# A change to a kernel

A Trainium2 kernel in raw Bass. Each change is traced through the code before it is run; then its result is given, and at the end why.

## The inputs

From the reference program:

~~~python
D_MODEL = 1024
BATCH = 1
SEQ = 256
DEPTH = 1
DEC_BATCH = 1
DEC_SEQ = 64
PAST_LEN = 256
CHUNK = 64
EPS = 1e-6
GDN_HEADS = 4
GDN_DK = 128
GDN_DV = 128
CONV_W = 4
GDN_QK = GDN_HEADS * GDN_DK
GDN_VW = GDN_HEADS * GDN_DV
CONV_DIM = 2 * GDN_QK + GDN_VW
MLA_HEADS = 4
Q_RANK = 384
KV_RANK = 256
NOPE_DIM = 128
ROPE_DIM = 64
V_DIM = 128
QK_DIM = NOPE_DIM + ROPE_DIM
ROPE_THETA = 10000.0
Q_BLOCK = 128
MIX_WIDTH = GDN_VW + MLA_HEADS * V_DIM
IN_WIDTH = CONV_DIM + GDN_VW + 2 * GDN_HEADS + Q_RANK + KV_RANK + ROPE_DIM
N_MEM = 256
MEM_HEADS = 4
MEM_HEAD_DIM = 128
N_EXPERTS = 32
TOP_K = 4
D_FF = D_MODEL
SWIGLU_ALPHA = 1.702
SWIGLU_LIMIT = 7.0
MOE_BLOCK = 128
kernel_name = 'hybrid_gdn_mla_memxattn_moe_stream_step'
F32 = jnp.float32
~~~

The reference program's inputs, by name, type and shape:

~~~text
x_prompt: float32 [1, 256, 1024]
x_sample: float32 [1, 64, 1024]
cache_kv_latent: float32 [1, 1, 256, 256]
cache_k_rope: float32 [1, 1, 256, 64]
state_gdn: float32 [1, 1, 4, 128, 128]
state_conv: float32 [1, 1, 3, 1536]
cache_mem_k: float32 [1, 1, 256, 4, 128]
cache_mem_v: float32 [1, 1, 256, 4, 128]
mem_prompt: float32 [1, 256, 1024]
norm_mix: float32 [1, 1024]
w_in: float32 [1, 1024, 2760]
conv_w: float32 [1, 4, 1536]
a_log: float32 [1, 4]
dt_bias: float32 [1, 4]
gdn_norm: float32 [1, 128]
q_a_norm: float32 [1, 384]
w_qb: float32 [1, 384, 768]
kv_a_norm: float32 [1, 256]
w_kvb: float32 [1, 256, 1024]
q_norm: float32 [1, 192]
k_nope_norm: float32 [1, 128]
k_rope_norm: float32 [1, 64]
w_out: float32 [1, 1024, 1024]
norm_mem: float32 [1, 1024]
mem_norm: float32 [1, 1024]
w_mq: float32 [1, 1024, 512]
w_mk: float32 [1, 1024, 512]
w_mv: float32 [1, 1024, 512]
mq_norm: float32 [1, 128]
mk_norm: float32 [1, 128]
w_mo: float32 [1, 512, 1024]
norm_ffn: float32 [1, 1024]
w_router: float32 [1, 1024, 32]
b_router: float32 [1, 32]
w_gu: float32 [1, 32, 1024, 2048]
b_gu: float32 [1, 32, 2048]
w_down: float32 [1, 32, 1024, 1024]
b_down: float32 [1, 32, 1024]
~~~

## The kernel

This version passes the check below. Parts that the changes do not touch are left out, as marked.

~~~python
from contextlib import ExitStack
import numpy as np
import concourse.bass as bass
from concourse import mybir
F32 = mybir.dt.float32
BF16 = mybir.dt.bfloat16
I32 = mybir.dt.int32
ALU = mybir.AluOpType
ACT = mybir.ActivationFunctionType
AX = mybir.AxisListType.X
P = 128
D = 1024
KD = D // P
SEQ, DEC, PAST = 256, 64, 256
T = SEQ + DEC
TB = (T + P - 1) // P
# ... lines 17 to 29 left out
E, TOPK, FF = 32, 4, 1024
# ... lines 31 to 56 left out
    half = ROPE // 2
# ... lines 58 to 70 left out
def trunk_kernel(nc, x_prompt, x_sample, cache_kv_latent, cache_k_rope, state_gdn, state_conv, cache_mem_k,
# ... lines 72 to 76 left out
    with ctx:
# ... lines 78 to 80 left out
        def sem(name):
            if name not in sems:
                sems[name] = ctx.enter_context(nc.semaphore(name))
            return sems[name]
        ONCE = {
            "tensor": ["ab_tr", "gcum_mm", "gbc_mm", "qm_mm", "rank_mm", "cnt_mm", "gt_tr", "start_mm",
                       "list_mm"],
            "scalar": ["bexp_ready", "egc_ready", "kpe_ev", "gt_ev"],
# ... lines 89 to 94 left out
        def at(name):
            engine = next(engine for engine in ONCE if name in ONCE[engine])
            return sem(engine + "_events"), ONCE[engine].index(name) + 1
# ... lines 98 to 101 left out
        V, KV = VK[:, 0:8192], VK[:, 8192:12288]
        KT = KV[:, 2816:4096]
        RH = sb("small_weights", 6912)
        R, HM = RH[:, 0:4352], RH[:, 4352:6912]
        X = sb("x", TB * D)
# ... lines 107 to 111 left out
        PS = [ctx.enter_context(nc.psum_tensor(f"bank{i}", [P, 512], F32)) for i in range(8)]
# ... lines 113 to 152 left out
        x3 = X[:, :].rearrange("p (b d) -> p b d", b=TB)
# ... lines 154 to 167 left out
        GROUPS = [(0, 4), (4, 8), (8, 10)]
# ... lines 169 to 173 left out
        MT, KQ = units(3840, W), units(4480, W)
        TT2 = W[:, 5120:6400].rearrange("p (n a i) -> p n a i", n=NU2, a=2)
        pinv = units(6400, W)
        wT = W[:, 7040:8320].rearrange("p (s n i) -> p s n i", s=2, n=NU2)
        squares_junk = XS[:, 1536:2304]
        rope_tmp = XS[:, 2304:2816]
        vtok = XS[:, 0:1280].rearrange("p (n d) -> p n d", n=NU2)
        vnew = XS[:, 1280:1536].rearrange("p (u d) -> p u d", u=2)
        ebc = XS[:, 1536:2816].rearrange("p (s n i) -> p s n i", s=2, n=NU2)
        g2, decT, decB = units(3912, V), units(5192, V), units(5832, V)
        cqT = V[:, 2608:3568].rearrange("p (k t) -> p k t", k=3)
        latT = HM[:, 1280:2432].rearrange("p (k t) -> p k t", k=2)
        kT = W[:, 16512:18816].rearrange("p (h t) -> p h t", h=H)
        vk = W[:, 18816:21376].rearrange("p (b n) -> p b n", b=5)
        qTn = W[:, 21376:22656].rearrange("p (h t) -> p h t", h=H)
        qTr = W[0:ROPE, 22656:23936].rearrange("p (h t) -> p h t", h=H)
        kpeT = W[0:ROPE, 23936:24512]
        gstate = X[:, 0:1024].rearrange("p (s n) -> p s n", s=2)
        qraw = X[:, 1024:1792]
        lat_past = X[:, 1792:2304].rearrange("p (b n) -> p b n", b=2)
        kpe_past = X[:, 2304:2432].rearrange("p (b n) -> p b n", b=2)
        otok = X[:, 2432:2688].rearrange("p (u d) -> p u d", u=2)
        gts, beta, gcum, egc, kds = (SM[:, 200 + NU2 * i:200 + NU2 * (i + 1)] for i in range(5))
        t10a, t10b = SM[:, 250:260], SM[:, 260:270]
        eal = SM[:, 270:274]
        st = SM[:, 344:364]
        ssq = SM[:, 364:376]
        eglast = SM[:, 380:400].rearrange("p (s n) -> p s n", s=2)
        amx = SM[:, 400:402]
        asum = SM[:, 402:404]
        arec = SM[:, 404:406]
        lat_ss = SM[:, 408:417].rearrange("p (n b) -> p n b", n=3)
        lat_junk = [W[:, 22208:22592], W[:, 24320:24576], W[:, 22144:22208]]
        head_ss = SM[:, 432:480].rearrange("p (n h) -> p n h", h=H)
        prob = R[:, 1024:1664].rearrange("p (u n) -> p u n", u=2)
        probT = R[:, 1664:2432].rearrange("p (u n) -> p u n", u=2)
        om = V[:, 6272:7552].rearrange("p (h t) -> p h t", h=H)
        qmT = R[:, 2432:3712].rearrange("p (h t) -> p h t", h=H)
        cs_out = W[0:3, 13312:16384].rearrange("p (s n) -> p s n", s=2)
        wmq_sb = W[:, 0:4096].rearrange("p (k n) -> p k n", k=KD)
        wmo_sb = W[:, 4096:8192].rearrange("p (k n) -> p k n", k=4)
        xT = XS[:, 0:KD * T].rearrange("p (k t) -> p k t", k=KD)
        xsq = R[:, 3712:4352].rearrange("p (u t) -> p u t", u=2)
        qsq = V[:, 0:1280].rearrange("p (h t) -> p h t", h=H)
        qvar = V[:, 1280:2560].rearrange("p (h t) -> p h t", h=H)
        eps2 = R[:, 3712:4032]
# ... lines 220 to 225 stand in the diff
        def fixed(e):
            return [tile_at(TILES * e + t) for t in range(TILES)]
        def turned(i, c):
            return [(ap, name, i * (16 * TURN * TILES // SLOTN) + count)
                    for ap, name, count in (tile_at(TILES * (1 + c) + t) for t in range(TILES))]
        def extra(j):
            return [(slot_sb[t], f"ld_slot{t}", j * 16 + 16 * (TILES * E // SLOTN + 1)) for t in range(TILES)]
        xparts = V[:, 0:4608].bitcast(BF16).rearrange("p (b s d) -> p b s d", b=TB, s=3)
        bdn = V[0:E, 4608:5632]
        wr_sb = V[:, 5632:5888].rearrange("p (k n) -> p k n", k=KD)
        gateT = R[0:E, 1960:2344]
        slotT = R[:, 1024:1024 + TB * P]
        xgT = R[:, 1408:1920].rearrange("p (k t) -> p k t", k=KD)
        gt_sb, sig_sb, up_sb = XS[:, 0:512], XS[:, 512:1024], XS[:, 1024:1536]
        act_sb = XS[:, 1536:2048]
        actT = XS[:, 2048:2560].rearrange("p (k t) -> p k t", k=4)
        y_sb = XS[:, 2560:3072]
        sel = R[0:96, 1920:1952].bitcast(BF16)
        gcur = R[:, 1952:1955]
        gate = KT[:, 0:96].rearrange("p (b e) -> p b e", b=TB)
        rpos = KT[:, 256:355].rearrange("p (b e) -> p b e", b=TB)
        mask = KT[:, 356:452].rearrange("p (b e) -> p b e", b=TB)
        lg = KT[:, 452:560].rearrange("p (b e) -> p b e", b=TB)
        mrep = KT[:, 560:668].rearrange("p (b e) -> p b e", b=TB)
        top8 = KT[:, 668:692].rearrange("p (b e) -> p b e", b=TB)
        rep8 = KT[:, 692:716].rearrange("p (b e) -> p b e", b=TB)
        S = KT[:, 716:908].bitcast(BF16).rearrange("p (b a s) -> p b a s", b=TB, a=2)
        id3 = KT[0:96, 908:925].bitcast(BF16)
        identb = KT[:, 1212:1276].bitcast(BF16)
        cnt, tot, start = KT[0:E, 988:989], KT[0:E, 989:990], KT[0:E, 990:991]
        flags, pos4 = KT[0:E, 992:996], KT[0:E, 996:1000]
        hot = KT[0:E, 1000:1128].rearrange("p (b s) -> p b s", b=XTRA)
        xlist = KT[:, 1128:1200].bitcast(I32)
        ntop = KT[:, 1200:1203]
        gsum = KT[:, 1203:1206]
        def bcast(ap, shape, *axes):
            for a in axes:
                ap = ap.unsqueeze(a)
            return ap.broadcast_to(shape)
        def pieces(f):
            return [(upad[:, f, 0:SEQ], 0, SEQ), (upad[:, f, SEQ + 3:SEQ + 3 + DEC], SEQ, DEC)]
        kraws = [X[:, 1024:1536], W[:, 6400:6912]]
        def half(s):
            return slice(CH * s, CH * s + CH)
        def chunk(c):
            return slice(c * CH, (c + 1) * CH) if c < 4 else slice(SEQ + 3, SEQ + 3 + CH)
# ... lines 272 to 337 left out
        def _(sp):
# ... lines 339 to 344 left out
            load(x3[:, 0:2, :], b_major(x_prompt[0]), "ld_x")
            load(x3[0:DEC, 2, :], x_sample[0], "ld_x")
# ... lines 347 to 397 left out
            load(x3[:, 0:2, :], b_major(x_prompt[0]), "ld_x")
            load(x3[0:DEC, 2, :], x_sample[0], "ld_x")
# ... lines 400 to 423 left out
            load(bdn, b_down[0], "ld_wr")
# ... lines 425 to 431 left out
            def refill(n, i):
                sp.wait_ge(sem("tile_used"), i * (TURN * TILES) + (n - SLOTN + 1))
                dst, name, _ = tile_at(n)
                sp.dma_start(dst, tile_rows(bass.ds(i * TURN + n // TILES, 1), n % TILES, False)).then_inc(sem(name), 16)
            with sp.Fori(0, (E - 2) // TURN) as i:
                for n in range(SLOTN, SLOTN + TURN * TILES):
                    refill(n, i)
            for n in range(SLOTN + (E - 2) // TURN * TURN * TILES, E * TILES):
# ... lines 440 to 444 left out
            def store_rows(b):
                rows = P if b < 2 else DEC
                dst = yp[0][b * P:b * P + rows, :] if b < 2 else ys[0]
                sp.dma_start(dst, x3[0:rows, b, :]).then_inc(sem("st_out"), 16)
            for n in range(2 * TB):
# ... lines 450 to 453 left out
                sp.dma_start(dst[:, c:c + 512], x3[0:rows, b, c:c + 512]).then_inc(sem("st_out"), 16)
            with sp.If(n_extra > 0):
                with sp.Fori(0, n_extra) as j:
# ... lines 457 to 467 left out
        def _(pool):
# ... lines 469 to 489 left out
            for b in range(TB):
                pool.wait_ge(sem("x3_sq"), b + 1)
                v = ssq[:, 8 + b:9 + b]
                pool.tensor_scalar(v, v, 1.0 / D, EPS, ALU.mult, ALU.add).then_inc(sem("x3_rstd"), 1)
# ... lines 494 to 496 left out
        def _(act):
# ... lines 498 to 512 left out
            for b in range(TB):
                if b:
                    act.wait_ge(sem("row_sq"), b)
                squares(x3, b, b, x_junk, "row_sq")
# ... lines 517 to 562 left out
            def evacuate(pos):
# ... lines 564 to 575 left out
                elif kind == "vt":
                    n0, n1 = GROUPS[i]
                    m = run(vtok[:, n0:n1, :], src[:, 0:P * (n1 - n0)].rearrange("p (n d) -> p n d", d=HD))
# ... lines 579 to 634 left out
            def keys_by_token(g):
                n0, n1 = GROUPS[g]
                act.wait_ge(sem("kt_mm"), g + 1)
                run(ktok[:, n0:n1, :], PS[PB[g]][:, 0:P * (n1 - n0)].rearrange("p (n d) -> p n d", d=HD)).then_inc(sem("kt_ev"), 1)
            def first_transposed(g):
                n0, n1 = GROUPS[g]
                act.wait_ge(sem("t0_tr"), g + 1)
                run(TT2[:, n0:n1, 0, :], PS[PB[g]][:, 0:CH * (n1 - n0)].rearrange("p (n i) -> p n i", i=CH))\
                    .then_inc(sem("kt_ev"), 1)
            def level_product(l, g):
                n0, n1 = GROUPS[g]
# ... lines 646 to 648 left out
                run(pinv[:, n0:n1, :], PS[PB[g]][:, 0:CH * (n1 - n0)].rearrange("p (n i) -> p n i", i=CH)).then_inc(sem("p_ev"), 1)
            def state_weights(g):
                n0, n1 = GROUPS[g]
                act.wait_ge(sem("w_mm"), g + 1)
                for s, banks in enumerate((PB, QB)):
                    m = run(wT[:, s, n0:n1, :], PS[banks[g]][:, 0:CH * (n1 - n0)].rearrange("p (n i) -> p n i", i=CH))
# ... lines 655 to 826 left out
            def square_rows(b):
                act.wait_ge(sem("x3_add"), 2 * b + 2)
                act.activation(xs3[:, b, :], x3[:, b, :], ACT.Square, accum_out=ssq[:, 8 + b:9 + b]).then_inc(sem("x3_sq"), 1)
# ... lines 830 to 860 left out
            run(gateT, PS[3][0:E, 0:384]).then_inc(mark("gt_ev"), 1)
            def sigmoid(it):
                act.wait_ge(sem("gt_ready"), it + 1)
                run(sig_sb, gt_sb, ACT.Sigmoid, scale=ALPHA).then_inc(sem("sig_ready"), 1)
            def copies(it):
                for i in range(2):
                    act.wait_ge(sem("actT_tr"), it * 2 + i + 1)
                    run(actT[:, 2 * i:2 * i + 2, :], PS[2 - 2 * i][:, 0:256].rearrange("p (k t) -> p k t", k=2))\
                        .then_inc(sem("actT_ev"), 1)
                act.wait_ge(sem("tile_used"), it * TILES + TILES)
# ... lines 871 to 873 left out
            with act.Fori(1, E) as it:
                sigmoid(it)
                copies(it)
            act.wait_ge(*at("list_ready"))
            n_extra = act.value_load(xlist[0:1, 2 * LIST:2 * LIST + 1], min_val=0, max_val=LIST - 1)
            with act.If(n_extra > 0):
                with act.Fori(0, n_extra) as j:
# ... lines 881 to 883 left out
        def _(pe):
            def mm(out, lhsT, rhs, start=True, stop=True):
                return pe.matmul(out, lhsT, rhs, start=start, stop=stop)
# ... lines 887 to 933 left out
            def project(pos, k0, k1, between=None):
# ... lines 935 to 949 left out
                if kind == "vt":
                    n0, n1 = GROUPS[i]
                    pe.wait_ge(sem("silu_done"), NU)
                    for n in range(n0, n1):
# ... lines 954 to 1004 left out
            def key_products(g):
                n0, n1 = GROUPS[g]
# ... lines 1007 to 1010 left out
                for n in range(n0, n1):
# ... lines 1012 to 1016 left out
            def keys_by_token(g):
                n0, n1 = GROUPS[g]
# ... lines 1019 to 1023 left out
                for n in range(n0, n1):
# ... lines 1025 to 1027 left out
            def first_transposed(g):
                n0, n1 = GROUPS[g]
                pe.wait_ge(sem("tt0"), g + 1)
                pe.wait_ge(sem("kt_ev"), g + 1)
                for n in range(n0, n1):
# ... lines 1033 to 1035 left out
            def level_product(l, g):
                n0, n1 = GROUPS[g]
# ... lines 1038 to 1042 left out
                for n in range(n0, n1):
# ... lines 1044 to 1046 left out
            def level_update(l, g):
                n0, n1 = GROUPS[g]
# ... lines 1049 to 1051 left out
                for n in range(n0, n1):
# ... lines 1053 to 1057 left out
            def state_weights(g):
                n0, n1 = GROUPS[g]
                pe.wait_ge(*at("kneg_ready"))
                pe.wait_ge(sem("tt_ev"), 3 * (len(LEVELS) - 2) + g + 1)
                for n in range(n0, n1):
# ... lines 1063 to 1291 left out
            def conv_states_and_x(n):
# ... lines 1293 to 1311 left out
                if XT_AT <= n < XT_AT + KD:
# ... lines 1313 to 1319 left out
                    for b in range(TB):
                        rows = P if b < 2 else DEC
                        m = tr(PS[6 + k % 2][:, b * P:b * P + rows], x3[0:rows, b, k * P:(k + 1) * P])
# ... lines 1323 to 1372 left out
            def rows_feature_major(b):
                rows = P if b < 2 else DEC
                for half in range(2):
                    pe.wait_ge(sem("x3_add"), 2 * b + 1 + half)
                    for k in range(4):
                        m = tr(PS[6 + half][:, k * P:k * P + rows], x3[0:rows, b, (4 * half + k) * P:(4 * half + k + 1) * P])
                    m.then_inc(sem("blk_tr"), 1)
            def x_and_mem_out(n):
                if X2_AT <= n < X2_AT + 2 * TB:
                    i = n - X2_AT
                    b, half = i // 2, i % 2
                    rows = P if b < 2 else DEC
                    if i < 2:
                        pe.wait_ge(sem("qm_step"), 4 - i)
                    else:
                        pe.wait_ge(sem("x2_ev"), i - 1)
                    for k in range(4):
                        m = tr(PS[6 + half][0:rows, k * P:(k + 1) * P], xT[:, 4 * half + k, b * P:b * P + rows])
                    m.then_inc(sem("blk_tr"), 1)
                if n in MO_AT:
                    mem_out(*MO_AT[n])
                if n == X3T_AT:
                    rows_feature_major(0)
            pe.wait_ge(sem("ld_vcache"), 16)
            pe.wait_ge(sem("km_ev"), 4)
            pe.wait_ge(sem("mk_ev"), 4)
            attention("mem", mem_units, x_and_mem_out)
            def router(b):
                rows = P if b < 2 else DEC
                pe.wait_ge(sem("x3_ev"), 2 * b + 2)
                for k in range(KD):
                    m = mm(PS[b][0:rows, 0:E], hT[:, k, b * P:b * P + rows], wr_sb[:, k, :], k == 0, k == KD - 1)
                m.then_inc(sem("lg_mm"), 1)
            rows_feature_major(1)
            mem_out_pair()
            pe.wait_ge(*at("wr_ready"))
            router(0)
            router(1)
            rows_feature_major(2)
            router(2)
            def ranks(b, a):
                return mm(PS[3][:, b * E:(b + 1) * E], ustrict if a == b else ones, mask[:, a, :], a == 0, a == b)
            def counts(b):
                return mm(PS[0][0:E, 0:1], mask[:, b, :], ones[:, 0:1], b == 0, b == TB - 1)
            pe.wait_ge(*at("mask01_ready"))
            for b, a in ((0, 0), (1, 0), (1, 1), (2, 0), (2, 1)):
                ranks(b, a)
            for b in range(2):
                counts(b)
            pe.wait_ge(*at("mask_ready"))
            ranks(2, 2).then_inc(mark("rank_mm"), 1)
            counts(2).then_inc(mark("cnt_mm"), 1)
            def gates_by_expert():
                pe.wait_ge(*at("gate_ready"))
# ... lines 1427 to 1443 stand in the diff
            def extra_list():
                pe.wait_ge(*at("hot_ready"))
                for a in range(XTRA):
                    mm(PS[3][0:1, 0:LIST], CO[0:E, C_EV:C_EV + 1], hot[:, a, :], a == 0, a == XTRA - 1)
                for a in range(XTRA):
                    mm(PS[3][0:1, LIST:2 * LIST], CO[0:E, C_EV + 1 + a:C_EV + 2 + a], hot[:, a, :], a == 0, a == XTRA - 1)
                mm(PS[3][0:1, 2 * LIST:2 * LIST + 1], ones[0:E, 0:1], tot).then_inc(mark("list_mm"), 1)
            def between_first(k):
                if k == 1:
# ... lines 1453 to 1466 stand in the diff
                    if len(passes) > 1:
                        pe.wait_ge(sem("parts_ready"), blocks[-1] + 1)
                    for k in range(KD):
                        for b in blocks:
                            for s in range(3):
                                first = b == 0 and s == 0 and (k == 0 or len(passes) == 1)
                                last = b == TB - 1 and s == 2 and (k == KD - 1 or len(passes) == 1)
                                m = mm(PS[4][:, k * SLOTS:(k + 1) * SLOTS], xparts[:, b, s, k * P:(k + 1) * P],
                                       S[:, b, 0, :], first, last)
                m.then_inc(sem("gather_mm"), 1)
                for b in range(TB):
                    m = pe.transpose(PS[5][:, 64 * b:64 * b + 64].bitcast(BF16), S[:, b, :, :].rearrange("p a s -> p (a s)"), identb)
                m.then_inc(sem("slots_tr"), 1)
            def gate_up(it, tiles, before=None, between=None):
                pe.wait_ge(sem("sel_ready"), it + 1)
                for g in range(2):
                    for half in range(2):
                        c = g * FF + half * 512
                        m = mm(PS[g][64 * half:64 * half + 64, :], sel, b3[:, c:c + 512], True, False)
                m.then_inc(sem("bias_mm"), 1)
                def part(k, g):
                    for half in range(2):
                        c = g * FF + half * 512
                        m = mm(PS[g][64 * half:64 * half + 64, :], xgT[:, k, :],
                               tiles[k // 2][0][:, 2 * FF * (k % 2) + c:2 * FF * (k % 2) + c + 512], False, k == KD - 1)
                    return m
                for k in range(KD - 2):
                    if k % 2 == 0:
                        pe.wait_ge(sem(tiles[k // 2][1]), tiles[k // 2][2])
                    part(k, 0)
                    m = part(k, 1)
                    if k % 2:
                        m.then_inc(sem("tile_used"), 1)
                    if before is not None and k in (1, 3, 5):
                        scatter(before, k // 2)
                    if between is not None:
                        between(k)
                pe.wait_ge(sem(tiles[GT - 1][1]), tiles[GT - 1][2])
                for k in (KD - 2, KD - 1):
                    m = part(k, 0)
                m.then_inc(sem("gate_mm"), 1)
                for k in (KD - 2, KD - 1):
                    m = part(k, 1)
                m.then_inc(sem("tile_used"), 1)
                if between is not None:
                    between(KD - 2)
            def down(it, tiles):
                pe.wait_ge(sem("act_ready"), it * 2 + 2)
                for j in range(4):
                    rows = act_sb.rearrange("p (t i) -> p i t", i=4)
                    m = tr(PS[2 - 2 * (j // 2)][:, (j % 2) * P:(j % 2 + 1) * P], rows[:, j, :])
                    if j % 2:
                        m.then_inc(sem("actT_tr"), 1)
                for n in range(2):
                    pe.wait_ge(sem("actT_ev"), it * 2 + 1)
                    pe.wait_ge(sem(tiles[GT + n][1]), tiles[GT + n][2])
                    for k in range(4):
                        if k == 2:
                            pe.wait_ge(sem("actT_ev"), it * 2 + 2)
                        for half in range(2):
                            m = mm(PS[3][64 * half:64 * half + 64, :], actT[:, k, 64 * n:64 * n + 64],
                                   tiles[GT + n][0][:, FF * k + 512 * half:FF * k + 512 * half + 512],
                                   n == 0 and k == 0, n == 1 and k == 3)
                    m.then_inc(sem("tile_used"), 1)
            def scatter(it, b, bank=6, free=None):
                if b == 0:
                    pe.wait_ge(sem("y_ev"), it + 1)
                    pe.wait_ge(sem("slotT_ready"), it + 1)
                pe.wait_ge(sem("acc_done"), it * (2 * TB) + (2 * (b if free is None else free) + 1))
                for half in range(2):
                    part = slice(64 * half, 64 * half + 64)
                    mm(PS[bank + half][:, :], slotT[part, b * P:(b + 1) * P], y_sb[part, :])\
                        .then_inc(sem("scat_mm"), 1)
            pe.wait_ge(sem("x3_part"), 2 * TB)
            gather(0, ((0, 1), (2,)))
# ... lines 1542 to 1548 stand in the diff
            def expert(it, tiles):
                pe.wait_ge(sem("xg_ready"), it + 1)
# ... lines 1551 to 1561 stand in the diff
            n_extra = pe.value_load(xlist[0:1, 2 * LIST:2 * LIST + 1], min_val=0, max_val=LIST - 1)
            with pe.If(n_extra > 0):
                with pe.Fori(0, n_extra) as j:
                    gather(j + (E + 1))
                    pe.wait_ge(sem("xg_ready"), j + (E + 2))
                    gate_up(j + E, extra(j))
                    down(j + E, extra(j))
                    for b in range(TB):
                        scatter(j + E, b)
        @block.vector
        def _(dve):
            steps = [0]
            def link(ins):
                steps[0] += 1
                ins.then_inc(sem("dve_step"), 1)
                dve.wait_ge(sem("dve_step"), steps[0])
            def tt(out, a, b, op):
                return dve.tensor_tensor(out, a, b, op)
            def ts(out, a, s1, s2=None, op0=ALU.mult, op1=None):
                if op1 is None:
                    return dve.tensor_scalar(out, a, s1, None, op0)
                return dve.tensor_scalar(out, a, s1, s2, op0, op1)
            roots = [0]
            def rooted(ins):
                roots[0] += 1
                ins.then_inc(sem("var_ready"), 1)
                dve.wait_ge(sem("root_ready"), roots[0])
            def rstd(dst, sums, n):
                rooted(ts(dst, sums, 1.0 / n, EPS, ALU.mult, ALU.add))
            def head_norm(x, sq, rows, heads, width, gain=None):
                s = st[0:rows, 0:heads]
                link(tt(sq, x, x, ALU.mult))
                link(dve.tensor_reduce(s, sq, AX, ALU.add))
                rstd(s, s, width)
                last = tt(x, x, bcast(s, [rows, heads, width], 2), ALU.mult)
                if gain is not None:
                    link(last)
                    last = tt(x, x, bcast(gain, [rows, heads, width], 1), ALU.mult)
                return last
            scaled = [0]
            def scale_heads(x, rows, width, gain=None):
                n = HEAD_NORMS.index(scaled[0])
                scaled[0] += 1
                heads = x.shape[1]
                s = head_ss[0:rows, n % 12, 0:heads]
                rstd(s, s, width)
                last = tt(x, x, bcast(s, [rows, heads, width], 2), ALU.mult)
# ... lines 1609 to 1612 left out
            def rope(x, c, s, t):
# ... lines 1614 to 1620 left out
                return tt(x2, t[2], t[3], ALU.add)
            dve.memset(x3[DEC:P, 2, :], 0.0).then_inc(sem("xpad"), 1)
# ... lines 1623 to 1627 left out
            for b in range(TB):
                ts(xs3[:, b, :], x3[:, b, :], ssq[:, b:b + 1]).then_inc(sem("row_scaled"), 1)
# ... lines 1630 to 1645 left out
            def convolve(i):
# ... lines 1647 to 1654 left out
                for j in range(1, CW):
                    m = dve.scalar_tensor_tensor(out, upad[:, f, j:j + CU], convw[:, f, 3 + j:4 + j], out, ALU.mult, ALU.add)
# ... lines 1657 to 1667 left out
            def gates_in():
                dve.wait_ge(*at("bexp_ready"))
                dve.wait_ge(sem("ld_gn"), 144)
                for s in range(2):
                    m = tt(by_chunk(t10a[half(s), :]), PS[7][half(s), 0:8 * NC].rearrange("p (c a) -> p c a", c=NC)[:, :, s:H:2],
                           bcast(g_dt[half(s), s:H:2], [CH, NC, 2], 1), ALU.add)
                    link(m)
                dve.scalar_tensor_tensor(t10b, t10a, -1.0, t10a, ALU.mult, ALU.max).then_inc(mark("sp_abs"), 1)
            def gate_values():
                link(ts(beta, beta, 1.0, None, ALU.add))
                dve.reciprocal(beta, beta)
                dve.wait_ge(sem("sp_act"), 2)
                link(dve.scalar_tensor_tensor(gts, t10a, 0.0, t10b, ALU.max, ALU.add))
# ... lines 1681 to 1706 left out
            def key_products(g):
                n0, n1 = GROUPS[g]
                some = [P, n1 - n0, CH]
# ... lines 1710 to 1712 left out
                src = PS[QB[g]][:, 0:P * (n1 - n0)].rearrange("p (n a i) -> p n a i", a=2, i=CH)
                link(tt(MT[:, n0:n1, :], src[:, :, 1, :], decB[:, n0:n1, :], ALU.mult))
                tt(KQ[:, n0:n1, :], src[:, :, 0, :], decT[:, n0:n1, :], ALU.mult).then_inc(sem("kq_ev"), 1)
                link(tt(cmasks[0][:, n0:n1, :], MT[:, n0:n1, :], bcast(lvl_masks[:, 0, :], some, 1), ALU.mult))
                tt(TT2[:, n0:n1, 1, :], bcast(eye2, some, 1), cmasks[0][:, n0:n1, :], ALU.subtract).then_inc(sem("tt0"), 1)
# ... lines 1718 to 1723 left out
            def level_update(l, g):
                n0, n1 = GROUPS[g]
# ... lines 1726 to 1730 left out
                t = TT2[:, n0:n1, :, :].rearrange("p n a i -> p (n a i)")
                tt(t, t, PS[QB[g]][:, 0:P * (n1 - n0)], ALU.subtract).then_inc(sem("tt_ev"), 1)
# ... lines 1733 to 1779 left out
            def scan_b(c):
# ... lines 1781 to 1786 left out
                for h in range(H):
                    g = gstate[:, s, h * P:(h + 1) * P]
                    u, half_ = h // 2, h % 2
                    m = dve.scalar_tensor_tensor(g, g, eglast[:, half_, 2 * c + u:2 * c + u + 1], PS[5 + half_][:, u * P:(u + 1) * P],
                                                 ALU.mult, ALU.add)
# ... lines 1792 to 1860 left out
            def attention(tag, units, scale, after=None):
                for n in range(len(units) + 3):
                    if n < len(units):
# ... lines 1864 to 1868 left out
                        if masked:
                            link(tt(sc[:, nkeys - P:nkeys], sc[:, nkeys - P:nkeys], amask, ALU.add))
# ... lines 1871 to 1890 left out
            def x2_add(k):
                dve.wait_ge(sem("x2_mm"), k + 1)
                tt(xT[:, k, :], xT[:, k, :], PS[k % 2][:, 0:T], ALU.add).then_inc(sem("x2_add"), 1)
# ... lines 1894 to 1911 left out
            dve.memset(x3[DEC:P, 2, :], 0.0).then_inc(sem("xpad"), 1)
# ... lines 1913 to 1917 left out
            ts(eps2, PS[6][:, 0:T], EPS / D, EPS * EPS, ALU.mult, ALU.add).then_inc(mark("eps_ready"), 1)
            dve.wait_ge(*at("eps_ready"))
            for h in range(H):
                dve.wait_ge(sem("x2_ss"), KD + h + 1)
                dve.scalar_tensor_tensor(qvar[:, h, :], PS[(0, 1, 7, 6)[h]][:, 0:T], 1.0 / HD, eps2, ALU.mult, ALU.add)\
# ... lines 1923 to 1927 left out
            def x2_rows(i):
# ... lines 1929 to 1933 left out
                dve.tensor_copy(x3[0:rows, b, 512 * half:512 * half + 512], PS[6 + half][0:rows, :])\
                    .then_inc(sem("x2_ev"), 1)
            def x3_add(i):
# ... lines 1937 to 1940 left out
                xx = x3[0:rows, b, 512 * half:512 * half + 512]
                r0 = 64 * half if b == 2 else 0
                tt(xx, xx, PS[6 + half][r0:r0 + rows, :], ALU.add).then_inc(sem("x3_add"), 1)
            def x3_scale(b):
                dve.wait_ge(sem("x3_rstd"), 2 * b + 2)
                ts(xs3[:, b, :].rearrange("p (m i t) -> p m i t", i=2, t=P), x3[:, b, :].rearrange("p (m t i) -> p m i t", t=P, i=2),
# ... lines 1947 to 1953 left out
            def first_blocks(n):
                if X2_AT <= n < X2_AT + 2 * TB:
                    x2_rows(n - X2_AT)
                if n in MO_AT:
                    b, half = MO_AT[n]
                    x3_add(2 * b + half)
# ... lines 1960 to 1970 left out
            dve.memset(rpos, -1.0)
            dve.memset(KT[0:96, 908:925], 0.0)
            dve.memset(lg[:, :, E:E + 4], BIG)
            dve.memset(rep8[:, :, 4:8], BIG)
            dve.tensor_copy(identb, ident)
            link(dve.memset(xlist, 0))
            dve.tensor_copy(id3[:, 0:E], CO[0:96, C_E3:C_E3 + E])
            x3_add(4)
            x3_rest(1)
            x3_add(5)
            def top_k(b):
                rows = P if b < 2 else DEC
                dve.wait_ge(sem("lg_mm"), b + 1)
                dve.wait_ge(sem("x3_rstd"), 2 * b + 2)
                link(dve.scalar_tensor_tensor(lg[0:rows, b, 0:E], PS[b][0:rows, 0:E], ssq[0:rows, 8 + b:9 + b],
                                              g_router[0:rows, :], ALU.mult, ALU.add))
                link(dve.max(top8[0:rows, b, :], lg[0:rows, b, 0:E]))
                dve.tensor_copy(rep8[0:rows, b, 0:TOPK], top8[0:rows, b, 0:TOPK])
                m = ts(ntop[0:rows, b:b + 1], top8[0:rows, b, 0:1], -1.0)
                link(m)
                link(dve.match_replace(mrep[0:rows, b, :], rep8[0:rows, b, :], lg[0:rows, b, :], NEG))
                link(tt(mask[0:rows, b, :], mrep[0:rows, b, 0:E], lg[0:rows, b, 0:E], ALU.not_equal))
            top_k(0)
            last_part(1)
            top_k(1)
            dve.memset(KT[:, 1205:1206], 0.0).then_inc(mark("mask01_ready"), 1)
            x3_scale(2)
            top_k(2)
            dve.memset(KT[:, 1206:1207], 0.0).then_inc(mark("mask_ready"), 1)
            dve.memset(KT[:, 1207:1208], 0.0).then_inc(mark("top_ready"), 1)
            x3_rest(2)
            dve.wait_ge(*at("rank_mm"))
            r = rpos[:, :, 0:E]
            link(dve.scalar_tensor_tensor(r, PS[3][:, 0:96].rearrange("p (b e) -> p b e", b=TB), 1.0, mask,
                                          ALU.add, ALU.mult))
            link(ts(r, r, 1.0, None, ALU.subtract))
            dve.wait_ge(*at("cnt_mm"))
            link(dve.tensor_copy(cnt, PS[0][0:E, 0:1]))
            link(ts(flags, CO[0:E, C_TH:C_TH + XTRA], cnt, None, ALU.is_lt))
            dve.tensor_reduce(tot, flags, AX, ALU.add).then_inc(mark("tot_ready"), 1)
            def gates():
                dve.wait_ge(sem("gate_exp"), TB)
                link(tt(gate, gate, mask, ALU.mult))
                for b in range(TB):
                    rows = P if b < 2 else DEC
                    link(dve.tensor_reduce(gsum[0:rows, b:b + 1], gate[0:rows, b, :], AX, ALU.add))
# ... lines 2017 to 2029 stand in the diff
                link(ts(pos4, CO[0:E, C_EV + 1:C_EV + 1 + XTRA], start, -1.0, ALU.add, ALU.add))
                sh = [E, XTRA, LIST]
                link(tt(hot, bcast(iota[0:E, 0:LIST], sh, 1), bcast(pos4, sh, 2), ALU.is_equal))
                tt(hot, hot, bcast(flags, sh, 2), ALU.mult).then_inc(mark("hot_ready"), 1)
            def extra_list():
                dve.wait_ge(*at("list_mm"))
                dve.tensor_copy(xlist[0:1, 0:2 * LIST + 1], PS[3][0:1, 0:2 * LIST + 1]).then_inc(mark("list_ready"), 1)
            def slots(e, first):
                sh = [P, TB, 2, SLOTS]
                rank = rpos[:, :, bass.ds(e, 1)]
                io = iota[:, 0:SLOTS] if first is None else iota[:, bass.ds(first, SLOTS)]
                tt(S, bcast(io, sh, 1, 1), bcast(rank, sh, 3), ALU.is_equal).then_inc(sem("slots_ready"), 1)
            def select(e):
                dve.tensor_copy(sel, id3[:, bass.ds(e, 1)].broadcast_to([96, SLOTS])).then_inc(sem("sel_ready"), 1)
            def rows_in(g):
                dve.wait_ge(sem("gather_mm"), g + 1)
                tt(xgT, PS[4][:, :].rearrange("p (k t) -> p k t", k=KD), bcast(c_ffn2, [P, KD, SLOTS], 2), ALU.mult)\
                    .then_inc(sem("xg_ready"), 1)
            def rows_back(g):
                dve.wait_ge(sem("slots_tr"), g + 1)
                dve.tensor_copy(slotT, PS[5][:, 0:TB * 64].bitcast(BF16)).then_inc(sem("slotT_ready"), 1)
            def activations(it):
                dve.wait_ge(sem("gate_mm"), it + 1)
                ts(gt_sb, PS[0][:, :], LIMIT, None, ALU.min).then_inc(sem("gt_ready"), 1)
                dve.wait_ge(sem("tile_used"), it * TILES + GT)
                ts(up_sb, PS[1][:, :], LIMIT, -LIMIT, ALU.min, ALU.max)
                dve.wait_ge(sem("sig_ready"), it + 1)
                tt(sig_sb, gt_sb, sig_sb, ALU.mult).then_inc(sem("act_ready"), 1)
                dve.wait_ge(sem("act_ready"), it * 2 + 1)
                dve.scalar_tensor_tensor(act_sb, up_sb, 1.0, sig_sb, ALU.add, ALU.mult).then_inc(sem("act_ready"), 1)
            def accumulate(it, e, second=6):
                dve.tensor_copy(gcur, gate[:, :, bass.ds(e, 1)].rearrange("p b a -> p (b a)")).then_inc(sem("gcur_ready"), 1)
                dve.wait_ge(sem("gcur_ready"), it + 1)
                for n in range(2 * TB):
                    b, half = n // 2, n % 2
                    rows = P if b < 2 else DEC
                    dve.wait_ge(sem("scat_mm"), it * (2 * TB) + (n + 1))
                    xx = x3[0:rows, b, 512 * half:512 * half + 512]
                    bank = (second if b == 1 else 6) + half
                    dve.scalar_tensor_tensor(xx, PS[bank][0:rows, :], gcur[0:rows, b:b + 1], xx, ALU.mult, ALU.add)\
                        .then_inc(sem("acc_done"), 1)
            slots(0, None)
            select(0)
            last_part(2)
            gates()
            rows_in(0)
# ... lines 2076 to 2097 stand in the diff
            with dve.If(n_extra > 0):
                dve.wait_ge(sem("st_out"), 16 * (2 * TB))
                with dve.Fori(0, n_extra) as j:
                    e = dve.value_load(xlist[0:1, bass.ds(j, 1)], min_val=0, max_val=E - 1)
                    part = dve.value_load(xlist[0:1, bass.ds(j + LIST, 1)], min_val=1, max_val=XTRA)
                    dve.wait_ge(sem("slots_tr"), j + (E + 1))
                    slots(e, part * SLOTS)
                    dve.wait_ge(sem("bias_mm"), j + E)
                    select(e)
                    rows_in(j + (E + 1))
                    rows_back(j + (E + 1))
                    activations(j + E)
                    accumulate(j + E, e)
                    dve.wait_ge(sem("acc_done"), j * (2 * TB) + ((E + 1) * (2 * TB) + 1))
            dve.memset(KT[:, 1210:1211], 0.0).then_inc(mark("y_final"), 1)
_INS = ['x_prompt', 'x_sample', 'cache_kv_latent', 'cache_k_rope', 'state_gdn', 'state_conv', 'cache_mem_k',
        'cache_mem_v', 'mem_prompt', 'norm_mix', 'w_in', 'conv_w', 'a_log', 'dt_bias', 'gdn_norm', 'q_a_norm',
        'w_qb', 'kv_a_norm', 'w_kvb', 'q_norm', 'k_nope_norm', 'k_rope_norm', 'w_out', 'norm_mem', 'mem_norm',
        'w_mq', 'w_mk', 'w_mv', 'mq_norm', 'mk_norm', 'w_mo', 'norm_ffn', 'w_router', 'b_router', 'w_gu', 'b_gu',
        'w_down', 'b_down']
_OUTS = [(1, SEQ, D), (1, DEC, D), (1, 1, SEQ, KV_RANK), (1, 1, SEQ, ROPE), (1, 1, H, HD, HD), (1, 1, 3, CONV_DIM),
         (1, 1, NMEM, H, HD), (1, 1, NMEM, H, HD), (1, 1, DEC, KV_RANK), (1, 1, DEC, ROPE), (1, 1, H, HD, HD),
         (1, 1, 3, CONV_DIM)]
def kernel(**inputs):
    import concourse.bacc as bacc
    from concourse.bass_utils import run_bass_kernel_spmd
    nc = bacc.Bacc("TRN2", target_bir_lowering=False, num_devices=1)
    arrays, args = {}, []
    for name in _INS:
        a = np.ascontiguousarray(inputs[name])
        arrays[f"in_{name}"] = a
        args.append(nc.dram_tensor(f"in_{name}", a.shape, F32, kind="ExternalInput").ap())
    arrays["in_consts"] = constants()
    args.append(nc.dram_tensor("in_consts", (P, C_N), F32, kind="ExternalInput").ap())
    for i, shape in enumerate(_OUTS):
        args.append(nc.dram_tensor(f"out_{i}", shape, F32, kind="ExternalOutput").ap())
    trunk_kernel(nc, *args)
    r = run_bass_kernel_spmd(nc, [arrays], core_ids=[0])
    return tuple(r.results[0][f"out_{i}"] for i in range(len(_OUTS)))
~~~

## The check

Each version is built for the chip and then run in the instruction-level simulator with its race detector on. The run must end, and the outputs must be finite and agree with the reference within bounds. A version can fail by a data race, a semaphore race, a deadlock, NaN or inf, wrong values, a read of memory that it has not written, or a refusal by the build. The simulator fills memory that was never written with NaN and refuses most reads of bytes that still belong to an earlier tile.

## Change 1, to the kernel above

~~~diff
--- before.py
+++ after.py
@@ -220,6 +220,7 @@
         braw = X[0:96, 0:2048]
         b3 = R[0:96, 0:1024].bitcast(BF16)
         GT, TILES, SLOTN, TURN = 4, 6, 8, 4
+        LATE = E - 1 - 2 * TB
         slot_sb = [W[:, 4 * FF * n:4 * FF * (n + 1)] for n in range(6)] + [VK[:, 5888:9984], RH[:, 2816:6912]]
         def tile_at(n):
             return slot_sb[n % SLOTN], f"ld_slot{n % SLOTN}", 16 * (n // SLOTN + 1)
@@ -1427,17 +1428,13 @@
                 for b in range(TB):
                     m = tr(PS[3][0:E, b * P:(b + 1) * P], gate[:, b, :])
                 m.then_inc(mark("gt_tr"), 1)
-            def down_bias(n0, n1):
-                if n0 == 0:
+            def down_bias(n):
+                b, half = n // 2, n % 2
+                rows = P if b < 2 else DEC
+                if n == 0:
                     pe.wait_ge(*at("gt_ev"))
-                    pe.wait_ge(sem("slotT_ready"), 1)
-                for n in range(n0, n1):
-                    b, half = n // 2, n % 2
-                    rows = P if b < 2 else DEC
-                    if n >= 4:
-                        pe.wait_ge(sem("y0_add"), n - 3)
-                    mm(PS[4 + n % 4][0:rows, :], gateT[:, b * P:b * P + rows], bdn[:, 512 * half:512 * half + 512])\
-                        .then_inc(sem("y0_mm"), 1)
+                mm(PS[4][0:rows, :], gateT[:, b * P:b * P + rows], bdn[:, 512 * half:512 * half + 512])\
+                    .then_inc(sem("y0_mm"), 1)
             def extra_starts():
                 pe.wait_ge(*at("tot_ready"))
                 mm(PS[2][0:E, 8:9], ustrict[0:E, 0:E], tot).then_inc(mark("start_mm"), 1)
@@ -1453,14 +1450,8 @@
                     gates_by_expert()
                 elif k == 2:
                     extra_starts()
-                elif k == 3:
-                    down_bias(0, 2)
-                elif k == 4:
-                    down_bias(2, 4)
                 elif k == 5:
                     extra_list()
-                elif k == 6:
-                    down_bias(4, 6)
             def gather(n, passes=((0, 1, 2),)):
                 pe.wait_ge(sem("slots_ready"), n + 1)
                 for blocks in passes:
@@ -1542,7 +1533,7 @@
             pe.wait_ge(sem("xg_ready"), 1)
             pe.wait_ge(sem("b3_step"), 6)
             gate_up(0, fixed(0), between=between_first)
-            pe.wait_ge(sem("y0_add"), 2 * TB)
+            pe.wait_ge(sem("slotT_ready"), 1)
             gather(1)
             pe.wait_ge(*at("list_ready"))
             down(0, fixed(0))
@@ -1551,11 +1542,19 @@
                 gate_up(it, tiles, it - 1)
                 gather(it + 1)
                 down(it, tiles)
-            with pe.Fori(0, (E - 2) // TURN) as i:
+            with pe.Fori(0, (LATE - 1) // TURN) as i:
                 for c in range(TURN):
                     expert(i * TURN + (1 + c), turned(i, c))
-            for e in range(1 + (E - 2) // TURN * TURN, E):
-                expert(e, fixed(e))
+            for e in range(LATE, E):
+                n = e - LATE
+                pe.wait_ge(sem("xg_ready"), e + 1)
+                if n < 2 * TB:
+                    down_bias(n)
+                gate_up(e, fixed(e), e - 1)
+                if n < 2 * TB:
+                    pe.wait_ge(sem("y0_add"), n + 1)
+                gather(e + 1)
+                down(e, fixed(e))
             scatter(E - 1, 0)
             scatter(E - 1, 1, bank=0, free=0)
             scatter(E - 1, 2, free=1)
@@ -2017,13 +2016,12 @@
                     link(dve.reciprocal(gsum[0:rows, b:b + 1], gsum[0:rows, b:b + 1]))
                     link(ts(gate[0:rows, b, :], gate[0:rows, b, :], gsum[0:rows, b:b + 1]))
                 dve.memset(KT[:, 1208:1209], 0.0).then_inc(mark("gate_ready"), 1)
-            def bias_rows(n0, n1):
-                for n in range(n0, n1):
-                    b, half = n // 2, n % 2
-                    rows = P if b < 2 else DEC
-                    dve.wait_ge(sem("y0_mm"), n + 1)
-                    xx = x3[0:rows, b, 512 * half:512 * half + 512]
-                    tt(xx, xx, PS[4 + n % 4][0:rows, :], ALU.add).then_inc(sem("y0_add"), 1)
+            def bias_rows(n):
+                b, half = n // 2, n % 2
+                rows = P if b < 2 else DEC
+                dve.wait_ge(sem("y0_mm"), n + 1)
+                xx = x3[0:rows, b, 512 * half:512 * half + 512]
+                tt(xx, xx, PS[4][0:rows, :], ALU.add).then_inc(sem("y0_add"), 1)
             def extra_starts():
                 dve.wait_ge(*at("start_mm"))
                 link(dve.tensor_copy(start, PS[2][0:E, 8:9]))
@@ -2076,22 +2074,30 @@
             rows_back(0)
             slots(1, None)
             extra_starts()
-            bias_rows(0, 4)
             extra_list()
-            bias_rows(4, 6)
             activations(0)
             select(1)
             rows_in(1)
-            dve.wait_ge(sem("y0_add"), 2 * TB)
+            dve.wait_ge(sem("x3_add"), 2 * TB)
             dve.memset(KT[:, 1209:1210], 0.0).then_inc(sem("acc_done"), 1)
-            with dve.Fori(1, E) as it:
+            def sums_of(it):
                 accumulate(it - 1, it - 1)
                 dve.wait_ge(sem("acc_done"), it * (2 * TB) + 1)
+            def next_expert(it):
                 rows_back(it)
                 slots(it + 1, None)
                 activations(it)
                 select(it + 1)
                 rows_in(it + 1)
+            with dve.Fori(1, LATE) as it:
+                sums_of(it)
+                next_expert(it)
+            for it in range(LATE, E):
+                sums_of(it)
+                if it - LATE < 2 * TB:
+                    bias_rows(it - LATE)
+                    dve.wait_ge(sem("y0_add"), it - LATE + 1)
+                next_expert(it)
             accumulate(E - 1, E - 1, second=0)
             dve.wait_ge(sem("acc_done"), E * (2 * TB) + 1)
             n_extra = dve.value_load(xlist[0:1, 2 * LIST:2 * LIST + 1], min_val=0, max_val=LIST - 1)
~~~

### Trace

**Step 1. The hunks in order.**
- Constant: `LATE = E - 1 - 2 * TB` = 32 - 1 - 6 = 25.
- PE `down_bias`: now one row/half per call, always in `PS[4]`. It waits `gt_ev` only at n = 0, and the `slotT_ready` and `y0_add` waits inside it are gone.
- PE `between_first`: the `down_bias` calls at k = 3, 4 and 6 are gone. k = 1 `gates_by_expert`, k = 2 `extra_starts` and k = 5 `extra_list` remain.
- PE after `gate_up(0)`: the wait `y0_add` 6 becomes `slotT_ready` 1.
- PE loop: the Fori runs (25 - 1) // 4 = 6 turns, then static experts 25..31, with `down_bias(n)`, `y0_add` and `gather`.
- DVE `bias_rows(n)`: a single call reading `PS[4]`.
- DVE start: both `bias_rows` calls are gone, and `y0_add` 6 becomes `x3_add` 6.
- DVE loop: Fori(1, 25), then static 25..31 with `bias_rows`.

**Step 2. Loop split.** On PE, i = 0 gives experts 1..4, i = 3 gives 13..16 and i = 5 gives 21..24. The static part takes 25..31, so each of 1..31 occurs once. For e = 25, `fixed(25)` starts at tile 150: slot 6, count 16*(18+1) = 304. The turned form for c = 0, i = 6 would give tile 6 (slot 6, count 16) plus 6*(16*4*6//8 = 48) = 304, which is the same. On DVE, 1..24 are dynamic and 25..31 static. At it = 31, `slots(32, None)` reads column 32 of `rpos`, which is 33 wide and set to -1. The counts agree.

**Step 3. Do the late operands survive until expert 25?** `bdn` is V[0:32, 4608:5632], and slot 6 begins at VK column 5888. `gateT` is R 1960:2344; slot 7 begins at RH 2816, `gcur` ends at 1955, `slotT` covers 1024:1408 and `xgT` 1408:1920. W slots end at 24576 of another tensor. `KT` begins at VK 11008, above slot 6's end at 9984. No printed expert-phase write lands in `bdn` or `gateT`, so the bytes persist.

**Step 4. `PS[4]` in the late experts.** At e = 25, `pe.wait_ge(sem("xg_ready"), 26)` follows DVE's `rows_in(25)`, the last reader of gather 25's result. `down_bias(0)` then writes `PS[4]`, and `y0_mm` becomes 1. DVE waits for 1, adds, and raises `y0_add` to 1. PE waits for `y0_add` 1 before `gather(26)` writes `PS[4]`. At e = 30, n = 5: b = 2, rows 64, `y0_mm` 6, `y0_add` 6. At e = 31 neither side does a bias. The bias matmul starts and stops in one instruction, and the later gather starts each column group with `first`, so cleared bits harm nothing. Ordered.

**Step 5. Can PE and DVE wait on each other there?** PE at e = 25 issues the scatters of expert 24 inside `gate_up`. They need `acc_done` from DVE's `accumulate(24)`, which waits on PE only for `scat_mm`. After it DVE does `bias_rows(0)`, whose `y0_mm` was issued before `gate_up`. `activations(25)` needs `gate_mm`, which is signalled before PE's `y0_add` wait. PE's wait is met before `rows_in(26)` is reached. No cycle is present.

**Step 6. x3 on DVE.** The skill page on the Vector engine says a same-engine read-after-write is not safe by itself. `sums_of(25)` waits `acc_done` 25*6 + 1 = 151, covering all six sums of expert 24. After `bias_rows`, `dve.wait_ge(sem("y0_add"), 1)` covers the add before the next accumulate. At the beginning, `x3_add` 6 covers all six residual adds. The x3 updates are linked.

**Step 7. The removed `PS[5]` protection.** `gather(1)` transposes into `PS[5]`, which `rows_back(0)` read. `pe.wait_ge(sem("slotT_ready"), 1)` replaces the old order. `PS[4]` was freed by `xg_ready` 1, and `S` by `slots_ready` 2. Banks 6 and 7 now lose their bias contents and gain no user in between.

**Step 8. What else did the removed `down_bias(0, 2)` provide?** It contained `pe.wait_ge(*at("gt_ev"))` at k = 3, before `extra_list` at k = 5. The question is who now orders the users of bank 3.
- k = 1: `tr(PS[3][0:E, b * P:(b + 1) * P], gate[:, b, :])` writes `PS[3][0:32, 0:384]` and marks `gt_tr`.
- ACT: `run(gateT, PS[3][0:E, 0:384]).then_inc(mark("gt_ev"), 1)` reads those bytes.
- k = 2: `extra_starts` waits `tot_ready`, writes `PS[2]` and marks `start_mm`.
- k = 5: `extra_list` waits `hot_ready`, then `mm(PS[3][0:1, 0:LIST], ...)` writes partition 0. `hot` has 128 columns for XTRA*LIST. LIST's own line is left out, but any such columns within 0..2*LIST lie within 0:384, because `xlist` is 72 wide.

This is a write after ACT's read, in the same bank and quadrant.

**Step 9. Does `hot_ready` imply `gt_ev`?** DVE's path to it is `gates()`, `rows_in(0)`, `rows_back(0)`, `slots(1, None)`, then `extra_starts` with `dve.wait_ge(*at("start_mm"))`. It then builds `pos4` and `hot` from `CO`, `start`, `flags` and `iota`. The ACT event in that chain is `gate_exp`, which precedes `gate_ready` and therefore the transposes themselves, so it cannot imply the evacuation. `start_mm` comes from PE after the transposes were issued, and PE waited for nothing from ACT. The PE waits between k = 1 and k = 5 are `tot_ready`, the slot loads through `ld_slot` semaphores, and `hot_ready`. `scatter` is off because `before` is None. `gates_by_expert` and PE `extra_list` are printed whole and hold no `gt_ev` wait.

**Step 10. Does a later wait help?** The remaining `gt_ev` wait is in `down_bias(0)` at expert 25, long after. `down(0)` writing `PS[3]` sits behind `list_ready` and `act_ready`, which also comes after the list matmuls. Nothing therefore orders ACT's read of `PS[3]` before PE's list write. The PSUM page names simultaneous access to one bank and quadrant by two engines as a collision and tells the author to guard by semaphore. In practice several matmuls may separate them, so the values could well come out right, but the order is missing on every schedule.

**Step 11. Weighing.** The loop split, the late bank 4 handshake and the x3 links hold. The fault is the lost `gt_ev` wait that the k = 3 call supplied to `extra_list`. The forecast is a report by the race detector on `PS[3]`: ACT's read for `gateT` against PE's list matmul during expert 0. The residual doubt is whether the detector judges by missing order or by actual overlap in time.

Verdict before the run: it fails with a data race (chance of passing: 8 in 100).

### Result

The version failed with a data race.

~~~text
PsumBankConflict: PSUM bank conflict (core 0): PE WRITE(bank3) and the earlier Activation READ(bank3) both use PSUM bank 3, partitions 0-31, and nothing orders them: the earlier instruction is Activation instruction #364 and engine PE is only synchronized with Activation instructions through #363.
Prior Instruction I-1255 : ACT Activation wait:S[tensor_events]>=7 out=[dt.float32@small_weights_set+1960:[[6912, 32], [1, 384]]] in=[dt.float32@bank3_set:[[512, 32], [1, 384]], 0, 1, 0] func=ActivationFunctionType.Copy  update:S[scalar_events]++1
Current Instruction I-3184 :  PE Matmult wait:S[vector_events]>=22 out=[dt.float32@bank3_set:[[512, 1], [1, 32]]] in=[dt.float32@stream_set+12008:[[12288, 32], [1, 32]], dt.float32@const_set+1508:[[1586, 32], [1, 1]]] start_tensor_calc=True stop_tensor_calc=False tile_size=(32, 32) tile_position=(0, 0) 
~~~

## Trying a fix

Steps 8 to 11 found this fault: Activation #364 is the gateT copy awaiting tensor_events 7, `gt_tr`; the PE Matmult on bank3 is the first list product. PE needs `gt_ev` before writing; `extra_list` is the place, since that write is the first to reuse the bank.

~~~diff
--- before.py
+++ after.py
@@ -1440,4 +1440,5 @@
                 mm(PS[2][0:E, 8:9], ustrict[0:E, 0:E], tot).then_inc(mark("start_mm"), 1)
             def extra_list():
+                pe.wait_ge(*at("gt_ev"))
                 pe.wait_ge(*at("hot_ready"))
                 for a in range(XTRA):
~~~

The wait puts the gateT copy before every list matmul, and the late bias split stays. The copy needs only the transposes issued at k = 1, and the same wait stood at k = 3 in the passing version, so a deadlock is unlikely. The remaining risk is a second fault in the late bias experts that the first report hid, such as an ordering that rests on left-out lines; the printed handshakes on PS[4], PS[5] and x3 hold. Chance of passing: 88 in 100.

The patched version passed the check.

The run confirms that the `gt_ev` wait in `extra_list` orders the `gateT` copy before the list matmuls and that no second fault shows in the simulator; the patched version was not run on a chip. The patch cures the fault and keeps the whole late bias split. It rules out an overlap of PE's list matmuls with that copy, which the bank rule forbids anyway. The surviving wait in `down_bias(0)` is now redundant, and the printed code shows no other place to mend.

## Why change 1 failed

The deciding rule is that two engines on one bank and quadrant need semaphore order; it comes from the message and from the PSUM page of the Trainium skill. Before the change, the wait at k == 3 that announced `gateT` also protected the bank 3 write at k == 5. The chip does not arbitrate: an overlap raises `PSUM_COLLISION` and corrupts reads, and a late copy would take list values into `gateT`.

The trace in hindsight. The forecast was right, by the reported cause. Step 8 decided it by asking what else the removed `down_bias(0, 2)` supplied. Step 9 confirmed that neither `start_mm` nor `gate_exp` stands in for `gt_ev`, and step 10 that the surviving wait comes too late.

One detail of step 5 is wrong: `scatter(24, 0)` waits for `acc_done` 145, which `accumulate(23)` already supplies, and only the scatters for b = 1 and 2 (147 and 149) need `accumulate(24)`. Its conclusion, no cycle, stands. Recounted: `fixed(25)` gives slot 6 and count 304, `acc_done` reaches 151, and KT starts at 11008. The message's `stream_set+12008` is then `hot` at 1000 in KT. Step 8 did without LIST's line, which is left out; the message shows 32 columns, inside 0:384.

The result settles the doubt in step 11: the checker judges by missing order. The pass of the patched version supports the conclusions of steps 2 to 7 in the simulator.

To carry over. When a block that contains a wait is moved later, list every subsequent instruction on that engine that relied on the wait. Include those that reuse the same PSUM bank for an unrelated result, and check that something else still orders each, or add a wait that does.
